# A change to a kernel

A Trainium2 kernel in raw Bass. Each change is traced through the code before it is run; then its result is given, and at the end why.

## The inputs

From the reference program:

~~~python
D_MODEL = 1024
BATCH = 1
SEQ = 1024
DEPTH = 1
DEC_BATCH = 8
DEC_SEQ = 1
PAST_LEN = 2048
PAGE_SIZE = 128
FFN_DIM = 2816
RWKV_HEADS = 8
RWKV_HEAD = 64
RWKV_DIM = RWKV_HEADS * RWKV_HEAD
DECAY_LORA = 64
ICLR_LORA = 64
GATE_LORA = 128
RWKV_PROJ = 3 * RWKV_DIM + DECAY_LORA + ICLR_LORA + GATE_LORA
LNX_EPS = 64e-5
MLA_HEADS = 8
QK_NOPE = 64
QK_ROPE = 32
V_HEAD = 64
Q_LORA = 768
KV_LORA = 256
CACHE_W = KV_LORA + QK_ROPE
MLA_SCALE = (QK_NOPE + QK_ROPE) ** -0.5
ROPE_BASE = 10000.0
Q_BLOCK = 128
MEM_TOKENS = 256
MEM_HEADS = 4
MEM_HEAD_DIM = 128
MEM_DIM = MEM_HEADS * MEM_HEAD_DIM
N_BRANCH = 3
IN_PROJ = RWKV_PROJ + Q_LORA + KV_LORA + QK_ROPE + MEM_DIM + N_BRANCH * D_MODEL
IN_SPLITS = (RWKV_PROJ,
             RWKV_PROJ + Q_LORA,
             RWKV_PROJ + Q_LORA + KV_LORA,
             RWKV_PROJ + Q_LORA + KV_LORA + QK_ROPE,
             RWKV_PROJ + Q_LORA + KV_LORA + QK_ROPE + MEM_DIM)
RMS_EPS = 1e-6
PAGE_POOL_SPARE = 4
~~~

The reference program's inputs, by name, type and shape:

~~~text
x_prompt: float32 [1, 1024, 1024]
x_sample: float32 [8, 1, 1024]
cache_mla: float32 [1, 160, 128, 288]
state_rwkv: float32 [1, 8, 8, 64, 64]
state_shift: float32 [1, 8, 1792]
cache_mem_k: float32 [1, 8, 256, 4, 128]
cache_mem_v: float32 [1, 8, 256, 4, 128]
page_table: int32 [8, 16]
mem_prompt: float32 [1, 256, 1024]
ffn1_pre: float32 [1, 1024]
ffn1_post: float32 [1, 1024]
ffn1_gate: float32 [1, 1024, 2816]
ffn1_up: float32 [1, 1024, 2816]
ffn1_down: float32 [1, 2816, 1024]
mix_pre: float32 [1, 1024]
mix_post: float32 [1, 1024]
w_in: float32 [1, 1024, 6432]
rwkv_mu: float32 [1, 1792]
rwkv_w0: float32 [1, 512]
rwkv_w2: float32 [1, 64, 512]
rwkv_a0: float32 [1, 512]
rwkv_a2: float32 [1, 64, 512]
rwkv_g2: float32 [1, 128, 512]
rwkv_k_k: float32 [1, 512]
rwkv_k_a: float32 [1, 512]
rwkv_r_k: float32 [1, 8, 64]
rwkv_lnx_g: float32 [1, 512]
rwkv_lnx_b: float32 [1, 512]
rwkv_w_o: float32 [1, 512, 1024]
mla_q_norm: float32 [1, 768]
mla_w_qb: float32 [1, 768, 768]
mla_kv_norm: float32 [1, 256]
mla_w_uk: float32 [1, 256, 8, 64]
mla_w_uv: float32 [1, 256, 8, 64]
mla_w_o: float32 [1, 512, 1024]
mem_norm: float32 [1, 1024]
mem_w_k: float32 [1, 1024, 512]
mem_w_v: float32 [1, 1024, 512]
mem_w_o: float32 [1, 512, 1024]
w_out: float32 [1, 1024, 1024]
ffn2_pre: float32 [1, 1024]
ffn2_post: float32 [1, 1024]
ffn2_gate: float32 [1, 1024, 2816]
ffn2_up: float32 [1, 1024, 2816]
ffn2_down: float32 [1, 2816, 1024]
~~~

## The kernel

This version passes the check below. Parts that the changes do not touch are left out, as marked.

~~~python
import numpy as np
import concourse.bass as bass
from concourse import mybir
from contextlib import ExitStack
F32 = mybir.dt.float32
ALU = mybir.AluOpType
ACT = mybir.ActivationFunctionType
AX = mybir.AxisListType
P = 128
D = 1024
DT = D // P
SEQ = 1024
DEC = 8
T = SEQ + DEC
NT = 3
TG = T // NT
FFN = 2816
FT = FFN // P
RMS_EPS = 1e-6
class Count:
    def __init__(self, k, name):
        self.sem = k.nc.alloc_semaphore(name=name)
        k.semaphores.append(self.sem)
        self.n = 0
    def up(self, instruction, by=1):
        instruction.then_inc(self.sem, by)
        self.n += by
        return self.n
class Kit:
    pass
def stage(program):
    def whole(k, *args, **kwargs):
        before, k.semaphores = k.semaphores, []
# ... lines 34 to 36 left out
        k.semaphores = before
# ... lines 38 to 41 left out
class InverseRms:
    def __init__(self, k, name, src, n, cols, half=1.0, second=False):
        self.k, self.src, self.n, self.cols, self.half = k, src, n, cols, half
        self.tiles = [(j, min(P, cols - j * P)) for j in range((cols + P - 1) // P)]
# ... lines 46 to 49 left out
        self.at = 3 * 512 if second else 0
        self.factor = k.psum_flat[:, self.at:self.at + cols]
        self.col = k.rms_col[:, (T // P + 1) * int(second):]
        self.act_s = Steps(k, name + "_squares", [("sq", f) for f in range(n)] + ["root"])
        self.dve_s = Steps(k, name + "_pairs", [("pair", i) for i in range(n // 2)] + ["sum", "inverse"])
        self.pe_s = Steps(k, name + "_sums", list(range(n // 2)) + ["spread"])
        self.chain = Count(k, name + "_inverse_chain")
    def columns(self, op):
        ins = op(self.col[:, 0:self.full], self.sums[:, 0:self.full, :])
# ... lines 59 to 71 left out
    def root(self, act):
        self.dve_s.wait(act, "sum")
# ... lines 74 to 79 left out
    def pairs(self, dve):
# ... lines 81 to 84 left out
    def inverse(self, dve):
        self.pe_s.wait(dve, self.n // 2 - 1)
        self.dve_s.done(self.columns(lambda out, x: self.k.nc.vector.tensor_reduce(out, x, AX.X, ALU.add)), "sum")
        self.act_s.wait(dve, "root")
        ins = self.columns(lambda out, x: self.k.nc.vector.reciprocal(out, out))
        if self.half != 1.0:
            self.chain.up(ins)
            dve.wait_ge(self.chain.sem, self.chain.n)
# ... lines 93 to 112 left out
def rms_norm(k, name, src, n, gain, dst=None, residual=None, half=1.0, cols=T, to_src=False, fetch=None):
# ... lines 114 to 119 left out
    to = src if to_src else residual
# ... lines 121 to 155 left out
def latent_norms(k, q_latent, q_gain, kv_latent, kv_gain):
    nc = k.nc
    both = [InverseRms(k, "q_norm", q_latent, QT, T), InverseRms(k, "kv_norm", kv_latent, KT, T, second=True)]
# ... lines 159 to 182 left out
class Steps:
    def __init__(self, k, name, steps, primed=False):
        self.sem = k.nc.alloc_semaphore(name=name)
        k.semaphores.append(self.sem)
        self.steps, self.per, self.primed, self.at = list(steps), len(steps), primed, 0
    def prime(self, eng):
        eng.sem_inc(self.sem, self.per)
    def done(self, ins, step):
        assert self.steps[self.at % self.per] == step, (self.steps[self.at % self.per], step)
        self.at += 1
        ins.then_inc(self.sem, 1)
    def wait(self, eng, step, it=0, before=0):
        n = self.steps.index(step) + 1 + self.per * (int(self.primed) - before)
        eng.wait_ge(self.sem, it * self.per + n)
RH, RN = 8, 64
RD = RH * RN
RT = RD // P
RPROJ = 3 * RD + 64 + 64 + 128
RPT = RPROJ // P
CH = 64
NCH = SEQ // CH
LNX_EPS = 64e-5
DECAY = float(np.exp(-0.5))
class HeadNorms:
# ... lines 207 to 209 left out
    def sum(self, j, square, groups=range(NT)):
# ... lines 211 to 216 left out
        for g in range(NT):
            ins = op(self.rows[:, grp(g)], self.k.ps[self.banks[g]][0:self.heads, 0:TG])
        return ins
    def spread(self, j, bank):
        for lo in range(0, T, 512):
            m = min(512, T - lo)
            ins = self.k.nc.tensor.matmul(self.k.psum_flat[:, 512 * bank + lo:512 * bank + lo + m],
                                          self.k.head_sel_t[:, j * P:(j + 1) * P], self.rows[:, lo:lo + m],
                                          start=True, stop=True)
        return ins
# ... lines 227 to 277 stand in the diff
        def _(sp):
            for f in range(QT + KT):
                sp.dma_start(k.B[:, f, :], k.latents[:, f, :]).then_inc(latents_landed.sem, 16)
# ... lines 281 to 471 stand in the diff
    names = "rwkvab"
    srcs = [x[:, :, SEQ:T] for x in (k.C[:, 8:12], k.C[:, 0:4], k.C[:, 12:16], k.C[:, 16:20], k.A[:, 0:4], k.A[:, 4:8])]
    srcs[1] = k.s_dec
    W = k.W[:, :, :].rearrange("p s c -> p (s c)")
    S = W[:, 0:2048].rearrange("p (i j) -> p i j", j=RN)
    tmp = W[:, 2048:4096].rearrange("p (i j) -> p i j", j=RN)
    rows = k.rwflat[0:DEC, 0:6 * RD].rearrange("p (m c) -> p m c", m=6)
    vec = W[:, 4096:4096 + 6 * 64].rearrange("p (m c) -> p m c", m=6)
    sa = W[:, 4480:4512]
    o = W[:, 4512:4544]
# ... lines 482 to 484 left out
    turned = Count(k, "vectors_turned")
# ... lines 486 to 489 left out
    chain = Count(k, "step_chain")
# ... lines 491 to 498 left out
    state = k.io["state_rwkv"][0].rearrange("b h (x i) j -> (b h x) i j", x=2)
    state_out = k.io["wkv_sample"][0].rearrange("b h (x i) j -> (b h x) i j", x=2)
    with nc.Block() as block:
        @block.sync
        def _(sp):
            sp.dma_start(S, state).then_inc(state_landed.sem, 16)
# ... lines 505 to 512 left out
            for q in range(2):
                sp.dma_start(k.io["wkv_prompt"][0, 0].rearrange("(h q) i j -> q i h j", q=2)[q],
                             k.st_rows[64 * q:64 * q + 64]).then_inc(stored.sem, 16)
            sp.wait_ge(stepped.sem, 1)
            sp.dma_start(state_out, S).then_inc(stored.sem, 16)
# ... lines 518 to 523 left out
        def _(pe):
            for m in range(6):
# ... lines 526 to 529 left out
                ins.then_inc(turned.sem, 1)
# ... lines 531 to 542 left out
        def _(act):
            nc.scalar.activation(srcs[1], srcs[1], ACT.Exp, scale=-DECAY)\
                .then_inc(decayed.sem, 1)
            for m in range(6):
                act.wait_ge(turned.sem, m + 1)
# ... lines 548 to 555 left out
        def _(dve):
            def link(ins):
                chain.up(ins)
                dve.wait_ge(chain.sem, chain.n)
# ... lines 560 to 571 left out
            nc.vector.tensor_tensor(S, S, tmp, ALU.add).then_inc(stepped.sem, 1)
            dve.wait_ge(stepped.sem, 1)
            link(nc.vector.tensor_tensor(tmp, S, over_rows(0), ALU.mult))
            nc.vector.tensor_reduce(o, tmp, AX.X, ALU.add).then_inc(stepped.sem, 1)
@stage
def rwkv_finish(k):
# ... lines 578 to 581 left out
    pe_s = Steps(k, "fin_sums", [x for j in range(RT + 1) for x in
                 ([("mean", j), ("bonus", j)] if j < RT else []) + ([("var", j - 1)] if j else [])] +
                 ["sums"] + [(m, j) for j in J for m in ("spread", "g")])
    act_s = Steps(k, "fin_functions", [("sq", j) for j in J] + ["root"] + [("g", j) for j in J])
    dve_s = Steps(k, "fin_elementwise", [x for j in J for x in [("rk", j), ("centred", j), ("bonus", j)]] + ["inverse"] +
                  [("norm", j) for j in J])
    chain = Count(k, "fin_chain")
    landed = Count(k, "g2_landed")
    g2 = k.W[:, 0, 0:RD]
    bonus, square, gate = k.A[:, 0:4], k.C[:, 4:8], k.C[:, 4:8]
    norms = HeadNorms(k)
    with nc.Block() as block:
        @block.sync
        def _(sp):
            sp.dma_start(g2, k.io["rwkv_g2"][0]).then_inc(landed.sem, 16)
# ... lines 597 to 643 left out
        def _(dve):
            def link(ins):
                chain.up(ins)
                dve.wait_ge(chain.sem, chain.n)
# ... lines 648 to 673 left out
class SplitWeights:
    def __init__(self, k, name, src, n):
        self.k, self.src, self.n = k, src, n
# ... lines 677 to 681 left out
    def load(self, sp, s, i):
        sp.dma_start(self.raw[s].rearrange("p (f c) -> p f c", f=DT), self.src(i)).then_inc(self.landed[s].sem, 16)
    def loads(self, sp):
        self.load(sp, 0, 0)
        self.load(sp, 1, 1)
        if self.n > 2:
            with sp.Fori(0, self.n // 2 - 1) as it:
                for s in range(2):
                    sp.wait_ge(self.low_made[s].sem, it + 1)
                    sp.sem_inc(self.k.settled.sem, 1)
# ... lines 692 to 708 left out
        ins = k.nc.tensor.matmul(out, parts[:, a, cols], k.XR[:, b, f, grp(g)],
                                 start=first and n == 0, stop=last and n == 2)
    return ins
MH_, RT_ = 8, 4
NOPE, ROPE, VH = 64, 32, 64
QH = NOPE + ROPE
QL, KVL = 768, 256
QT, KT = QL // P, KVL // P
# ... lines 717 to 720 left out
MEM, MH = 256, 4
# ... lines 722 to 728 left out
NQ = SEQ // P
class GroupRms:
    def __init__(self, k, name, src, sums_bank, spread_bank, over=1.0, lag=0):
        self.k, self.src, self.over = k, src, over
# ... lines 733 to 737 left out
        self.act_s = Steps(k, name + "_squares", [x for g in range(NT + lag) for x in
                                              [("sq", g, f) for f in range(DT)] * (g < NT) + [("root", g - lag)] * (g >= lag)])
        self.pool_s = Steps(k, name + "_pairs", [(g, i) for g in groups for i in range(DT // 2)])
        self.pe_s = Steps(k, name + "_sums", [x for g in range(NT + lag) for x in
                                              [("sums", g)] * (g < NT) + [("spread", g - lag)] * (g >= lag)])
        self.dve_s = Steps(k, name + "_inverse", [(m, g) for g in groups for m in ("sum", "inverse")])
# ... lines 744 to 748 left out
    def pairs(self, pool, g):
# ... lines 750 to 753 left out
    def add_up(self, pe, g):
        if g:
            self.dve_s.wait(pe, ("sum", g - 1))
        for i in range(DT // 2):
            self.pool_s.wait(pe, (g, i))
# ... lines 759 to 764 left out
        self.dve_s.done(self.k.nc.vector.tensor_reduce(self.col[:, g], self.sums, AX.X, ALU.add), ("sum", g))
    def root(self, act, g):
        self.dve_s.wait(act, ("sum", g))
# ... lines 768 to 776 left out
        for j, at in enumerate(SUB):
# ... lines 778 to 782 left out
        self.k, self.src, self.result_ready, self.over = k, src, result_ready, over
# ... lines 784 to 798 left out
        self.act_s = Steps(k, name + "_squares", steps)
        self.pool_s = Steps(k, name + "_sums", [x for x in order if x[1]])
        self.pe_s = Steps(k, name + "_columns", [(m, g) for g in range(NT) for m in ("sums", "spread")])
        self.dve_s = Steps(k, name + "_inverse", [("inverse", g) for g in range(NT)])
# ... lines 803 to 820 left out
        for j, at in enumerate(SUB):
# ... lines 822 to 835 left out
        for j, at in enumerate(SUB):
# ... lines 837 to 845 left out
        self.tiles = [k.xin[:, i, :] for i in range(n)] + [k.rs[0:DEC, 0:D]]
        self.rows = [P] * n + [DEC]
        self.bank = [k.ps[4 + b][:, :].rearrange("p (f t) -> p f t", f=4) for b in range(4)]
# ... lines 849 to 852 left out
        self.pe_s = Steps(k, "x_turned", [(i, q) for i in range(n + 1) for q in range(2)] + ["spread"])
        self.act_s = Steps(k, "x_functions", [x for i in range(n + 1) for x in
                           [("sq", i), (i, 1)] + [("high", g, f) for g in self.after(i) for f in range(DT)] +
                           (["root"] if i == n else [])])
        self.dve_s = Steps(k, "x_copies", [x for i in range(n + 1) for x in
                           [(i, 0)] + [("low", g) for g in self.after(i)]] + ["inverse"] + [("factor", g) for g in range(NT)])
# ... lines 859 to 873 left out
        for dst, x in self.k.const_loads:
# ... lines 875 to 926 left out
        for lo, hi, m in ((0, n, P), (n, n + 1, DEC)):
# ... lines 928 to 948 left out
        for lo, hi, m in ((0, n, P), (n, n + 1, DEC)):
# ... lines 950 to 962 left out
class Ffn:
    def __init__(self, k, name, w_gate, w_up, w_down, entry, slots, first_raw=None):
        self.k, self.entry, self.N = k, entry, FT // 2
        self.G = range(NT)
        U = self.U = ("gu0", "gu1", "down")
# ... lines 968 to 975 left out
        self.pe_s = Steps(k, name + "_products", self.gu_steps + self.dn_steps, primed=True)
        self.work = [("w", "gu1"), (0, 0), ("w", "down"), (0, 1), (0, 2), (1, 0), ("w", "gu0"), (1, 1), (1, 2)]
        def steps_of(kinds):
            return [s for m in self.work for s in ([m] if m[0] == "w" else [(x,) + m for x in kinds])]
        self.act_s = Steps(k, name + "_functions", steps_of(("sig", "hi")), primed=True)
        self.dve_s = Steps(k, name + "_sums", steps_of(("z", "u", "silu", "h", "lo")) + self.dn_steps, primed=True)
        self.first = Count(k, name + "_first_weights_high")
# ... lines 983 to 986 left out
    def load(self, sp, u, i):
# ... lines 988 to 1038 left out
    def gate_up(self, pe, it, ts=range(2)):
# ... lines 1040 to 1157 left out
        self.k, self.before, self.post, self.post_gain, self.next_gain = k, before, post, post_gain, next_gain
# ... lines 1159 to 1164 left out
        self.act_s = Steps(k, name + "_high", [(g, f) for g in groups for f in range(DT)])
        self.pool_s = Steps(k, name + "_added_pool", [(g, f) for g in groups for f in self.by_pool])
        self.dve_s = Steps(k, name + "_sums", [x for g in groups for x in
                           [y for f in range(DT) for y in [("norm", g, f)] + ([] if f in self.by_pool else [("add", g, f)])] +
                           [("low", g)]])
# ... lines 1170 to 1368 left out
class Project:
    def __init__(self, k, entry, vectors):
# ... lines 1371 to 1388 left out
        first = {(0, 0): 4, (0, 1): 5, (0, 2): 6, (1, 0): 7, (1, 1): 1, (1, 2): 2}
# ... lines 1390 to 1408 left out
        room = k.after_p
# ... lines 1410 to 1416 left out
    def load(self, sp, i):
# ... lines 1418 to 1424 left out
    def spill_to(self, i, g):
# ... lines 1426 to 1428 left out
        dst = {"latent": k.latents, "memory": k.mem_q}[x][:, j, grp(g)] if x != "key" else k.key_raw[:, grp(g)]
# ... lines 1430 to 1703 left out
def decode_attention(k):
    nc = k.nc
    NS, ITS = 4, DEC // 4
# ... lines 1707 to 2222 left out
    def done(self, eng):
        self.pe_l.wait(eng, self.last[-1])
# ... lines 2225 to 2270 left out
    def copy(self, act, g, s, it):
        k = self.k
        self.multiplied.wait(act, (g, s), it)
        self.copied.done(k.nc.scalar.activation(k.A[:, bass.ds(2 * it + s, 1), grp(g)],
                                                k.ps[self.bank[g, s]][:, 0:TG].rearrange("p (a t) -> p a t", a=1),
                                                ACT.Copy), (g, s))
# ... lines 2277 to 2281 left out
    def done(self, eng):
        self.multiplied.wait(eng, self.order[-1], self.its - 1)
# ... lines 2284 to 2354 left out
    def out(self, i, q):
        m = self.rows(i)
        return self.k.C[0:m, i, 4 * q * P:4 * (q + 1) * P], self.bank[2 * (i % 2) + q][0:m].rearrange("p f t -> p (f t)")
# ... lines 2358 to 2570 left out
def mla_prompt(k):
# ... lines 2572 to 2634 left out
    pe_steps = ["swap"] + [("rows", i) for i in range(NQ + 1)] + q_order
# ... lines 2636 to 2653 left out
    act_steps = hi_steps + [("k", 0, j) for j in range(2)] + [("v", 0, u) for u in range(4)] + [("exp", 0, 0), ("exp", 0, 1)]
    dve_steps = [("x", 0), ("x", 1), "swapped", "turned", "key"] + [("x", f) for f in Q6[2:]] + [("w", 0), "kept", ("w", 1)]
# ... lines 2656 to 2686 left out
    with nc.Block() as block:
# ... lines 2688 to 2743 left out
        def _(pe):
# ... lines 2745 to 2873 left out
            def output(m):
                n = 2 * m + 1
                p, quad = n // COUPLES, n // (2 * COUPLES)
                if m:
                    act_s.wait(pe, ("o", m - 1))
                if n % (2 * COUPLES) == 1:
                    act_s.wait(pe, ("v", quad, 3))
                for s in (large(n)[0], small(n)[0]):
                    at = group_at(s, n)
                    top = max(small(x)[1] if small(x)[0] == s else large(x)[1] for x in (n - 1, n))
                    for b in range(top + 1):
                        if s == large(n)[0]:
                            if b == 0:
                                act_s.wait(pe, ("t", n, 0))
                            if b == 4:
                                act_s.wait(pe, ("t", n, 1))
                        elif b == 0:
                            act_s.wait(pe, ("t", n, 2))
                        lo = P if b == top else 0
                        ins = nc.tensor.matmul(k.ps[6][rows_of(s), 256 * s + lo:256 * s + 256],
                                               k.mla_v[:, b, (2 * (p % 2) + s) * VH:(2 * (p % 2) + s + 1) * VH],
                                               k.mla_pT[:, at + b * 256 + lo:at + b * 256 + 256],
                                               start=(b == 0), stop=(b == top))
                pe_s.done(ins, ("o", m))
# ... lines 2898 to 2918 left out
        def _(act):
            def copy(out, x, step, scale=1.0):
                act_s.done(nc.scalar.activation(out, x, ACT.Copy, scale=scale), step)
# ... lines 2922 to 2998 left out
            def turned(n, u):
                s, i, b0, b1 = tiles_in(n)[u]
                pe_s.wait(act, ("t", n, u))
                at = group_at(s, n)
                dst = k.mla_pT[:, at + b0 * 256:at + b1 * 256].rearrange("p (b c) -> p b c", c=256)
                copy(dst[:, :, (i % 2) * P:(i % 2 + 1) * P],
                     k.ps[4 + unit(n, u) % 2][:, 0:(b1 - b0) * P].rearrange("p (b c) -> p b c", c=P), ("t", n, u))
# ... lines 3006 to 3187 left out
def memory(k, gain):
    nc = k.nc
    B8, M2, X2 = range(DEC), range(MTOK), range(2)
    area = k.B[:, :, :].rearrange("p a t -> p (a t)")
# ... lines 3192 to 3218 left out
    pe_steps = [("m", x) for x in range(4)] + ["q", ("K", 0), ("laid", 0), ("laid", 1), ("K", 1), ("laid", 2), ("laid", 3),
# ... lines 3220 to 3224 left out
    act_steps = ["squares", "root", "q", ("kT", 0), ("V", 0)] + [("q", h) for h in range(MH)] + [("kT", 1), ("V", 1), ("exp", 0)]
# ... lines 3226 to 3228 left out
    dve_steps = [("m", x) for x in range(4)] + ["inv", ("s", 0), ("s", 1), ("K", 0), ("s", 2), ("K", 1), ("s", 3), ("kT", 0),
# ... lines 3230 to 3241 left out
    with nc.Block() as block:
# ... lines 3243 to 3279 left out
        def _(pe):
# ... lines 3281 to 3303 left out
            def keys_turned(t):
                dve_s.wait(pe, ("K", t))
# ... lines 3306 to 3348 left out
            def output(n):
                act_s.wait(pe, ("t", n))
                if n:
                    act_s.wait(pe, ("o", n - 1))
                for t in M2:
                    ins = nc.tensor.matmul(k.ps[5][:, 0:2 * P], k.memV[:, t, n // 4 * P:(n // 4 + 1) * P],
                                           k.mem_pT[:, n % 2, t * 2 * P:(t + 1) * 2 * P], start=(t == 0), stop=(t == MTOK - 1))
                pe_s.done(ins, ("o", n))
# ... lines 3357 to 3450 left out
        def _(dve):
# ... lines 3452 to 3473 left out
            def keys(t):
                pe_s.wait(dve, ("K", t))
# ... lines 3476 to 3521 left out
            for n in range(STEPS):
# ... lines 3523 to 3535 left out
                if n == 2:
                    pe_s.wait(dve, "sum")
# ... lines 3538 to 3551 left out
def build(nc, dram, outs):
    k = Kit()
    k.nc = nc
    k.semaphores = []
    k.io = {**dram, **outs}
    with ExitStack() as ctx:
        k.ctx = ctx
        def sb(name, shape):
            return ctx.enter_context(nc.sbuf_tensor(name, shape, F32))
        base = (nc.sbuf_base + 31) // 32 * 32
        sb("area", [P, (3 * DT + 4) * T + 18 * D + 8])
        def at(name, shape, first, dtype=F32):
            return nc.alloc_sbuf_tensor_at(name, shape, dtype, offset=base + 4 * first)
        k.A, k.B, k.C = at("A", [P, DT, T], 0), at("B", [P, DT, T], DT * T), at("C", [P, FT, T], 2 * DT * T)
        k.W = at("W", [P, 2, FT * P], (2 * DT + FT) * T)
        k.XR = at("XR", [P, 2, DT, T], DT * T, R32)
        k.hidR = at("hidR", [P, 2, 2, T], 3 * DT * T, R32)
        k.wR = at("wR", [P, 3, 2, 2 * D], (3 * DT + 4) * T, R32)
        k.praw, k.pR = at("praw", [P, 2, D], (2 * DT + FT) * T), at("pR", [P, 2, 2, D], (2 * DT + FT) * T + 2 * D, R32)
        k.gateR = at("gateR", [P, 3, 2, D], (2 * DT + FT) * T, R32)
        k.w_o = at("w_o", [P, 3, 4 * P], (2 * DT + FT) * T + 6 * D)
        k.spare_w = at("spare_w", [P, 15 * RT * P], (2 * DT + FT) * T)
        k.wraw = at("wraw", [P, 3, 2 * D], (3 * DT + 4) * T + 12 * D)
        k.rs, k.sq = sb("rs", [P, T]), sb("sq", [P, 2, T])
# ... lines 3576 to 3581 stand in the diff
        k.ident, k.ones, k.headones = sb("ident", [P, P]), sb("ones", [P, P]), sb("headones", [P, P])
        k.eps_col, k.lnx_eps, k.mu_now = sb("eps", [P, 1]), sb("lnx_eps", [P, 1]), sb("mu_now", [P, 1])
        k.eps4_col = sb("eps4", [P, 1])
        k.vec = sb("vec", [P, sum(n for _, n in VECTORS)])
        shared = sb("shared", [P, 10 * CH + 2 * RT * RN])
        k.gram = shared[:, 0:2 * CH]
        k.masks = shared[:, 2 * CH:10 * CH].rearrange("p (i c) -> p i c", i=8)
        k.ST, k.st_rows = (shared[:, 10 * CH + i * RT * RN:10 * CH + (i + 1) * RT * RN].rearrange("p (h c) -> p h c", h=RT)
                           for i in range(2))
        k.inv = shared[:, 0:T]
# ... lines 3592 to 3648 left out
        k.latents = nc.dram_tensor("latents", [P, QT + KT, T], F32).ap()
        k.mem_q = nc.dram_tensor("mem_q", [P, MH, T], F32).ap()
        k.key_raw = nc.dram_tensor("key_raw", [ROPE, T], F32).ap()
# ... lines 3652 to 3706 left out
~~~

## The check

Each version is built for the chip and then run in the instruction-level simulator with its race detector on. The run must end, and the outputs must be finite and agree with the reference within bounds. A version can fail by a data race, a semaphore race, a deadlock, NaN or inf, wrong values, a read of memory that it has not written, or a refusal by the build. The simulator fills memory that was never written with NaN and refuses most reads of bytes that still belong to an earlier tile.

## Change 1, to the kernel above

~~~diff
--- before.py
+++ after.py
@@ -227,51 +227,57 @@
 @stage
 def rwkv_scan(k):
     nc = k.nc
-    nhead = [(h, q) for h in range(RT) for q in range(2)]
-    R2 = range(2)
+    R2, H4 = range(2), range(RT)
     LV = [2, 4, 8, 16, 32]
-    W0, W1 = k.W[:, 0], k.W[:, 1]
-    base = [W0, W1]
-    def view(s, at, c):
-        return base[s][:, at:at + RT * c].rearrange("p (h c) -> p h c", h=RT)
-    AR = [view(s, 0, 128) for s in R2]
-    Bt = [view(s, 512, 64) for s in R2]
-    Kt = [view(s, 768, 64) for s in R2]
-    Vt = [view(s, 1024, 64) for s in R2]
-    G1 = [view(s, 1280, 128) for s in R2]
-    G2 = [view(s, 1792, 128) for s in R2]
-    X = k.rw
-    def wide(s, i, c=64):
-        return X[:, s, i * 256:i * 256 + RT * c].rearrange("p (h c) -> p h c", h=RT)
-    Vm = [view(s, 2304, 64) for s in R2]
-    Bm = [view(s, 2560, 64) for s in R2]
-    Km = [wide(s, 0) for s in R2]
-    NT_ = [wide(s, 1) for s in R2]
-    Tm = [wide(s, 2) for s in R2]
-    TT = [wide(s, 3) for s in R2]
-    Ym = [wide(s, 4) for s in R2]
-    Wm = [wide(s, 5) for s in R2]
-    Um = [wide(s, 6) for s in R2]
-    ST = [k.ST, k.st_rows]
-    bank = [[k.ps[4 * s + b][:, :] for b in range(4)] for s in R2]
+    NP = NCH // 2
+    NU = RT * CH
+    room, work = k.spare_room, k.rwflat
+    def view(area, at, c):
+        return area[:, at:at + RT * c].rearrange("p (h c) -> p h c", h=RT)
+    def four(area, at, c):
+        return [[view(area, at + (2 * z + s) * RT * c, c) for s in R2] for z in R2]
+    def two(at):
+        return [view(work, at + s * NU, CH) for s in R2]
+    G1, G2 = four(room, 0, 2 * CH), four(room, 8 * NU, 2 * CH)
+    VB = [[room[:, 16 * NU + (2 * z + s) * 2 * NU:16 * NU + (2 * z + s + 1) * 2 * NU] for s in R2] for z in R2]
+    Vm, Bm = ([[view(VB[z][s], m * NU, CH) for s in R2] for z in R2] for m in R2)
+    Km = four(room, 24 * NU, CH)
+    TT = four(work, 0, CH)
+    Tm, NT_, Ym, Wm, Um = (two((4 + 2 * m) * NU) for m in range(5))
+    ST = [view(work, 14 * NU, CH), k.ST, k.st_rows]
+    Yb, Zb, Wb, Sb, Ob = (0, 1), (2, 3), 5, 6, 7
     def half(b, lo, c):
-        return b[:, lo:lo + RT * c].rearrange("p (h c) -> p h c", h=RT)
-    pe_s = Steps(k, "scan_products",
-                 [(m, s) for s in R2 for m in ("gram", "turned")] +
-                 [(m, s, l) for l in LV for m in ("Y", "Z") for s in R2][:-1] +
-                 [("W", 0), ("Z", 1, LV[-1]), ("U", 0), ("S", 0), ("W", 1), ("U", 1), ("O", 0), ("S", 1), ("O", 1)],
-                 primed=True)
-    act_s = Steps(k, "scan_copies",
-                  [("turned", s) for s in R2] + [("Y", s, l) for l in LV for s in R2] +
-                  [(m, s) for s in R2 for m in "WU"] + [("O", s) for s in R2], primed=True)
-    dve_s = Steps(k, "scan_masks_and_sums",
-                  [("gram", s) for s in R2] + [("first", s) for s in R2] +
-                  [("T", s, l) for l in LV for s in R2] + [("state", s) for s in R2], primed=True)
-    pool_s = Steps(k, "scan_operands", [("load", s) for s in R2] + [("level", s, l) for l in LV for s in R2])
-    load_c = Count(k, "scan_loads")
+        return k.ps[b][:, lo:lo + RT * c].rearrange("p (h c) -> p h c", h=RT)
+    def lane(t, h, q, lo=0, c=64):
+        return t[64 * q:64 * q + 64, h, lo:lo + c]
+    def now(tensor, first, c):
+        return tensor[:, first:first + RT, c * CH:(c + 1) * CH]
+    pe_steps, act_steps, dve_steps = [], [], []
+    for p in range(NP + 1):
+        a, b = 2 * p - 2, 2 * p - 1
+        this, past = p < NP, p > 0
+        pe_steps += [(m, p, 0) for m in ("g1", "g2", "g3") if this] + ([("W", a)] if past else [])
+        pe_steps += [(m, p, 0) for m in ("VB", "K") if this] + ([("U", a)] if past else [])
+        pe_steps += [(m, p, 1) for m in ("g1", "g2") if this] + ([("S", a)] if past else [])
+        pe_steps += [(m, p, 1) for m in ("g3", "VB", "K") if this]
+        act_steps += ([("W", a)] if past else []) + [(m, p, 0) for m in ("VB", "K") if this] + ([("U", a)] if past else [])
+        act_steps += [(m, p, 1) for m in ("VB", "K") if this]
+        dve_steps += [("G1", p, 0), ("G2", p, 0), ("Tm", p, 0), ("TT", p, 0), ("TmI", p, 0), ("first", p, 0),
+                      ("G1", p, 1), ("G2", p, 1)] if this else []
+        dve_steps += [("sum", a), ("state", a)] if past else []
+        dve_steps += [("Tm", p, 1), ("TT", p, 1), ("TmI", p, 1), ("first", p, 1)] if this else []
+        for i, l in enumerate(LV):
+            y = [("Y", p, s, l) for s in R2] if this else []
+            z = [("Z", p, s, l) for s in R2] if this else []
+            first = {2: [("W", b)], 4: [("S", b)]}.get(l, []) if past else []
+            second = {2: [("U", b)], 8: [("O", a)], 32: [("O", b)]}.get(l, []) if past else []
+            pe_steps += y + first + z + second
+            act_steps += y + [x for x in first if x[0] == "W"] + second
+            dve_steps += ([("sum", b), ("state", b)] if past and l == 4 else []) + ([("T", p, s, l) for s in R2] if this else [])
+    pe_s, act_s, dve_s = Steps(k, "scan_products", pe_steps), Steps(k, "scan_copies", act_steps), \
+        Steps(k, "scan_masks_and_sums", dve_steps)
+    pool_s = Steps(k, "scan_levels", [("level", p, s, l) for p in range(NP) for l in LV for s in R2])
     zeroed = Count(k, "scan_zeroed")
-    chain = Count(k, "scan_state_chain")
-    settled_at = Count(k, "scan_products_may_start")
     latents_landed = Count(k, "latents_landed")
     with nc.Block() as block:
         @block.sync
@@ -281,191 +287,246 @@
             sp.wait_ge(latents_landed.sem, 16 * (QT + KT))
         @block.gpsimd
         def _(pool):
-            nc.gpsimd.memset(ST[0][:, :, :], 0.0).then_inc(zeroed.sem, 1)
-            with pool.Fori(0, NCH // 2) as it:
-                for s in R2:
-                    pe_s.wait(pool, ("O", s), it, before=1)
-                    dve_s.wait(pool, ("state", s), it, before=1)
-                    at = bass.ds((it * 2 + s) * CH, CH)
-                    for src, dst in ((k.A[:, 0:4, at], AR[s][:, :, 0:64]), (k.C[:, 8:12, at], AR[s][:, :, 64:128]),
-                                     (k.A[:, 4:8, at], Bt[s]), (k.C[:, 12:16, at], Kt[s]),
-                                     (k.C[:, 16:20, at], Vt[s])):
-                        nc.gpsimd.tensor_copy(dst, src).then_inc(load_c.sem, 1)
-                    pool.wait_ge(load_c.sem, it * 10 + 5 * s + 5)
-                    pool_s.done(nc.gpsimd.tensor_copy(k.decay_now[:, s:s + 1, :],
-                                                      k.chunk_decay[:, bass.ds(it * 2 + s, 1), :]), ("load", s))
-                for l in LV:
+            nc.gpsimd.memset(ST[0], 0.0).then_inc(zeroed.sem, 1)
+            for p in range(NP):
+                for i, l in enumerate(LV):
                     for s in R2:
-                        dve_s.wait(pool, ("gram", s), it)
-                        if l > 2:
-                            pe_s.wait(pool, ("Y", s, l // 2), it)
-                        pool_s.done(nc.gpsimd.tensor_tensor(NT_[s], G1[s][:, :, 0:64], k.level_mask[l], ALU.mult),
-                                    ("level", s, l))
+                        if i == 0:
+                            dve_s.wait(pool, ("G1", p, s))
+                            if p:
+                                pe_s.wait(pool, ("Y", p - 1, s, LV[-1]))
+                        else:
+                            pe_s.wait(pool, ("Y", p, s, LV[i - 1]))
+                        pool_s.done(nc.gpsimd.tensor_tensor(NT_[s], G1[p % 2][s][:, :, 0:CH], k.level_mask[l], ALU.mult),
+                                    ("level", p, s, l))
         @block.tensor
         def _(pe):
-            pe_s.prime(pe)
-            pe.wait_ge(zeroed.sem, 1)
-            def settled():
-                pe.sem_inc(settled_at.sem, 1)
-            def mm(out, lhsT, rhs, start=True, stop=True, q=0):
+            def both(op):
+                for h in H4:
+                    for q in R2:
+                        ins = op(h, q)
+                return ins
+            def mm(out, lhsT, rhs, start=True, stop=True):
                 return nc.tensor.matmul(out, lhsT, rhs, start=start, stop=stop)
-            def lane(t, h, q, lo=0, c=64):
-                return t[64 * q:64 * q + 64, h, lo:lo + c]
-            with pe.Fori(0, NCH // 2) as it:
-                def carried_in(s):
-                    if s == 1:
-                        dve_s.wait(pe, ("state", 0), it)
+            def gram(p, s, m):
+                c = 2 * p + s
+                at = slice(c * CH, (c + 1) * CH)
+                bt, kt, kn = now(k.A, 4, c), now(k.C, 12, c), now(k.A, 0, c)
+                b = ("g1", "g2", "g3").index(m)
+                if s:
+                    dve_s.wait(pe, (("G1", "G2", "Tm")[b], p, 0))
+                elif p:
+                    if m == "g3":
+                        dve_s.wait(pe, ("T", p - 1, 0, LV[-1]))
                     else:
-                        dve_s.wait(pe, ("state", 1), it, before=1)
-                    act_s.wait(pe, ("turned", s), it)
-                    settled()
-                    for h, q in nhead:
-                        out = lane(half(bank[s][0], 0, 64), h, q)
-                        mm(out, lane(AR[s], h, q), lane(ST[s], h, q), stop=False)
-                        ins = mm(out, lane(G2[s], h, q), lane(Vm[s], h, q), start=False)
-                    pe_s.done(ins, ("W", s))
-                def solved(s):
-                    act_s.wait(pe, ("W", s), it)
-                    dve_s.wait(pe, ("T", s, LV[-1]), it)
-                    settled()
-                    for h, q in nhead:
-                        ins = mm(lane(half(bank[s][1], 0, 64), h, q), lane(TT[s], h, q), lane(Wm[s], h, q))
-                    pe_s.done(ins, ("U", s))
-                def state(s):
-                    act_s.wait(pe, ("U", s), it)
-                    settled()
-                    for h, q in nhead:
-                        out = lane(half(bank[s][3], 0, 64), h, q)
-                        mm(out, lane(Bm[s], h, q), lane(Um[s], h, q), stop=False)
-                        ins = mm(out, lane(Km[s], h, q), lane(Vm[s], h, q), start=False)
-                    pe_s.done(ins, ("S", s))
-                def rest(s):
-                    solved(s)
-                    state(s)
-                def output(s, pairs):
-                    for h in pairs:
-                        for q in range(2):
-                            o = lane(half(bank[s][2], 0, 64), h, q)
-                            mm(o, lane(ST[s], h, q), lane(AR[s], h, q, 64), stop=False)
-                            mm(o, lane(Um[s], h, q), lane(G1[s], h, q, 64), start=False, stop=False)
-                            ins = mm(o, lane(Vm[s], h, q), lane(G2[s], h, q, 64), start=False)
-                    return ins
-                for s in R2:
-                    b = bank[s]
-                    pool_s.wait(pe, ("load", s), it)
-                    act_s.wait(pe, ("O", s), it, before=1)
-                    dve_s.wait(pe, ("state", s), it, before=1)
-                    settled()
-                    for h, q in nhead:
-                        mm(lane(half(b[0], 0, 128), h, q, 0, 128), lane(Bt[s], h, q), lane(AR[s], h, q, 0, 128))
-                    for h, q in nhead:
-                        mm(lane(half(b[1], 0, 128), h, q, 0, 128), lane(Kt[s], h, q), lane(AR[s], h, q, 0, 128))
-                    for h, q in nhead:
-                        ins = mm(lane(half(b[2], 0, 64), h, q), lane(AR[s], h, q), lane(Bt[s], h, q))
-                    pe_s.done(ins, ("gram", s))
-                    for src, dst in ((Vt[s], half(b[3], 0, 64)), (Bt[s], half(b[3], 256, 64)), (Kt[s], half(b[2], 256, 64))):
-                        if src is Kt[s]:
-                            dve_s.wait(pe, ("gram", s), it)
-                            settled()
-                        for h, q in nhead:
-                            ins = mm(lane(dst, h, q), lane(src, h, q), k.ident[64 * q:64 * q + 64, 64 * q:64 * q + 64])
-                    pe_s.done(ins, ("turned", s))
+                        act_s.wait(pe, ("Y", p - 1, 1, LV[-1]))
+                if m == "g3":
+                    ins = both(lambda h, q: mm(lane(half(b, 0, CH), h, q), lane(kn, h, q), lane(bt, h, q)))
+                else:
+                    left = bt if m == "g1" else kt
+                    ins = both(lambda h, q: mm(k.ps[b][64 * q:64 * q + 64, h * 2 * CH:(h + 1) * 2 * CH]
+                                               .rearrange("p (a t) -> p a t", a=2), lane(left, h, q),
+                                               k.scan_ar[64 * q:64 * q + 64, h:h + 25:24, at]))
+                pe_s.done(ins, (m, p, s))
+            def turned(p, s, m):
+                c = 2 * p + s
+                if s:
+                    act_s.wait(pe, (m, p, 0))
+                elif p:
+                    if m == "VB":
+                        dve_s.wait(pe, ("T", p - 1, 1, LV[-1]))
+                    else:
+                        act_s.wait(pe, (m, p - 1, 1))
+                for n, src in enumerate((now(k.C, 16, c), now(k.A, 4, c)) if m == "VB" else (now(k.C, 12, c),)):
+                    dst = half(3 if m == "VB" else 4, n * NU, CH)
+                    ins = both(lambda h, q: mm(lane(dst, h, q), lane(src, h, q),
+                                               k.ident[64 * q:64 * q + 64, 64 * q:64 * q + 64]))
+                pe_s.done(ins, (m, p, s))
+            def carried_in(c):
+                z, s = c // 2 % 2, c % 2
+                if c:
+                    dve_s.wait(pe, ("state", c - 1))
+                else:
+                    pe.wait_ge(zeroed.sem, 1)
+                act_s.wait(pe, ("VB", c // 2, s))
+                dve_s.wait(pe, ("G2", c // 2, s))
+                kn, out = now(k.A, 0, c), half(Wb, 0, CH)
+                for h in H4:
+                    for q in R2:
+                        mm(lane(out, h, q), lane(kn, h, q), lane(ST[c % 3], h, q), stop=False)
+                    for q in R2:
+                        ins = mm(lane(out, h, q), lane(G2[z][s], h, q), lane(Vm[z][s], h, q), start=False)
+                pe_s.done(ins, ("W", c))
+            def solved(c):
+                z, s = c // 2 % 2, c % 2
+                act_s.wait(pe, ("W", c))
+                dve_s.wait(pe, ("T", c // 2, s, LV[-1]))
+                pe_s.done(both(lambda h, q: mm(lane(half(Wb, NU, CH), h, q), lane(TT[z][s], h, q), lane(Wm[s], h, q))), ("U", c))
+            def state(c):
+                z, s = c // 2 % 2, c % 2
+                act_s.wait(pe, ("U", c))
+                act_s.wait(pe, ("K", c // 2, s))
+                if c:
+                    dve_s.wait(pe, ("state", c - 1))
+                out = half(Sb, 0, CH)
+                for h in H4:
+                    for q in R2:
+                        mm(lane(out, h, q), lane(Bm[z][s], h, q), lane(Um[s], h, q), stop=False)
+                    for q in R2:
+                        ins = mm(lane(out, h, q), lane(Km[z][s], h, q), lane(Vm[z][s], h, q), start=False)
+                pe_s.done(ins, ("S", c))
+            def output(c, pairs):
+                z, s = c // 2 % 2, c % 2
+                r, out = now(k.C, 8, c), half(Ob, 0, CH)
+                if 0 in pairs:
+                    act_s.wait(pe, ("U", c))
+                    if c:
+                        act_s.wait(pe, ("O", c - 1))
+                for h in pairs:
+                    for q in R2:
+                        mm(lane(out, h, q), lane(ST[c % 3], h, q), lane(r, h, q), stop=False)
+                    for q in R2:
+                        mm(lane(out, h, q), lane(Um[s], h, q), lane(G1[z][s], h, q, CH), start=False, stop=False)
+                    for q in R2:
+                        ins = mm(lane(out, h, q), lane(Vm[z][s], h, q), lane(G2[z][s], h, q, CH), start=False)
+                if RT - 1 in pairs:
+                    pe_s.done(ins, ("O", c))
+            def inner(p, s, l):
+                i = LV.index(l)
+                pool_s.wait(pe, ("level", p, s, l))
+                dve_s.wait(pe, ("T", p, s, LV[i - 1]) if i else ("first", p, s))
+                if i == 0:
+                    dve_s.wait(pe, ("G2", p, 1))
+                pe_s.done(both(lambda h, q: mm(lane(half(Yb[s], 0, CH), h, q), lane(NT_[s], h, q), lane(Tm[s], h, q))),
+                          ("Y", p, s, l))
+            def outer(p, s, l):
+                z = p % 2
+                act_s.wait(pe, ("Y", p, s, l))
+                if l == LV[0]:
+                    act_s.wait(pe, ("VB", p, 1))
+                    dve_s.wait(pe, ("first", p, 1))
+                if l < LV[-1]:
+                    both(lambda h, q: mm(lane(half(Zb[s], 0, CH), h, q), lane(TT[z][s], h, q), lane(Ym[s], h, q)))
+                pe_s.done(both(lambda h, q: mm(lane(half(Zb[s], NU, CH), h, q), lane(Ym[s], h, q), lane(TT[z][s], h, q))),
+                          ("Z", p, s, l))
+            for p in range(NP + 1):
+                a, b = 2 * p - 2, 2 * p - 1
+                this, past = p < NP, p > 0
+                if this:
+                    for m in ("g1", "g2", "g3"):
+                        gram(p, 0, m)
+                if past:
+                    carried_in(a)
+                if this:
+                    turned(p, 0, "VB")
+                    turned(p, 0, "K")
+                if past:
+                    solved(a)
+                if this:
+                    gram(p, 1, "g1")
+                    gram(p, 1, "g2")
+                if past:
+                    state(a)
+                if this:
+                    gram(p, 1, "g3")
+                    turned(p, 1, "VB")
+                    turned(p, 1, "K")
                 for l in LV:
-                    for s in R2:
-                        b = bank[s]
-                        pool_s.wait(pe, ("level", s, l), it)
+                    if this:
+                        inner(p, 0, l)
+                        inner(p, 1, l)
+                    if past:
                         if l == 2:
-                            dve_s.wait(pe, ("first", s), it)
+                            carried_in(b)
+                        elif l == 4:
+                            state(b)
                         else:
-                            dve_s.wait(pe, ("T", s, l // 2), it)
-                        settled()
-                        for h, q in nhead:
-                            ins = mm(lane(half(b[0], 0, 64), h, q), lane(NT_[s], h, q), lane(Tm[s], h, q))
-                        pe_s.done(ins, ("Y", s, l))
-                    for s in R2:
-                        b = bank[s]
-                        act_s.wait(pe, ("Y", s, l), it)
-                        settled()
-                        if l < LV[-1]:
-                            for h, q in nhead:
-                                mm(lane(half(b[1], 0, 64), h, q), lane(TT[s], h, q), lane(Ym[s], h, q))
-                        for h, q in nhead:
-                            ins = mm(lane(half(b[1], 256, 64), h, q), lane(Ym[s], h, q), lane(TT[s], h, q))
-                        pe_s.done(ins, ("Z", s, l))
-                        if (s, l) == (0, LV[-1]):
-                            carried_in(0)
-                rest(0)
-                output(0, range(0, 2))
-                carried_in(1)
-                output(0, range(2, 3))
-                solved(1)
-                pe_s.done(output(0, range(3, 4)), ("O", 0))
-                state(1)
-                pe_s.done(output(1, range(4)), ("O", 1))
+                            output(*{8: (a, (2,)), 16: (b, (0,)), 32: (b, (2,))}[l])
+                    if this:
+                        outer(p, 0, l)
+                        outer(p, 1, l)
+                    if past:
+                        if l == 2:
+                            solved(b)
+                        else:
+                            output(*{4: (a, (0, 1)), 8: (a, (3,)), 16: (b, (1,)), 32: (b, (3,))}[l])
         @block.scalar
         def _(act):
-            act_s.prime(act)
-            with act.Fori(0, NCH // 2) as it:
-                for s in R2:
-                    b = bank[s]
-                    pe_s.wait(act, ("turned", s), it)
-                    nc.scalar.activation(Vm[s], half(b[3], 0, 64), ACT.Copy)
-                    nc.scalar.activation(Bm[s], half(b[3], 256, 64), ACT.Copy)
-                    act_s.done(nc.scalar.activation(Km[s], half(b[2], 256, 64), ACT.Copy), ("turned", s))
+            def copy(out, x, step):
+                pe_s.wait(act, step)
+                act_s.done(nc.scalar.activation(out, x, ACT.Copy), step)
+            for p in range(NP + 1):
+                a, b, z = 2 * p - 2, 2 * p - 1, p % 2
+                this, past = p < NP, p > 0
+                def turned(s):
+                    copy(VB[z][s], k.ps[3], ("VB", p, s))
+                    copy(Km[z][s], half(4, 0, CH), ("K", p, s))
+                def out(c):
+                    copy(k.C[:, 0:4, c * CH:(c + 1) * CH], half(Ob, 0, CH), ("O", c))
+                if past:
+                    copy(Wm[0], half(Wb, 0, CH), ("W", a))
+                if this:
+                    turned(0)
+                if past:
+                    copy(Um[0], half(Wb, NU, CH), ("U", a))
+                if this:
+                    turned(1)
                 for l in LV:
-                    for s in R2:
-                        pe_s.wait(act, ("Y", s, l), it)
-                        act_s.done(nc.scalar.activation(Ym[s], half(bank[s][0], 0, 64), ACT.Copy), ("Y", s, l))
-                for s in R2:
-                    b = bank[s]
-                    pe_s.wait(act, ("W", s), it)
-                    act_s.done(nc.scalar.activation(Wm[s], half(b[0], 0, 64), ACT.Copy), ("W", s))
-                    pe_s.wait(act, ("U", s), it)
-                    act_s.done(nc.scalar.activation(Um[s], half(b[1], 0, 64), ACT.Copy), ("U", s))
-                for s in R2:
-                    b = bank[s]
-                    pe_s.wait(act, ("O", s), it)
-                    act_s.done(nc.scalar.activation(k.C[:, 0:4, bass.ds((it * 2 + s) * CH, CH)],
-                                                    half(b[2], 0, 64), ACT.Copy), ("O", s))
+                    if this:
+                        for s in R2:
+                            copy(Ym[s], half(Yb[s], 0, CH), ("Y", p, s, l))
+                    if past:
+                        if l == 2:
+                            copy(Wm[1], half(Wb, 0, CH), ("W", b))
+                            copy(Um[1], half(Wb, NU, CH), ("U", b))
+                        if l == 8:
+                            out(a)
+                        if l == 32:
+                            out(b)
         @block.vector
         def _(dve):
-            dve_s.prime(dve)
-            with dve.Fori(0, NCH // 2) as it:
-                for s in R2:
-                    b = bank[s]
-                    pe_s.wait(dve, ("gram", s), it)
-                    pool_s.wait(dve, ("load", s), it)
-                    nc.vector.tensor_tensor(G1[s], half(b[0], 0, 128), k.gram_mask, ALU.mult)
-                    nc.vector.tensor_tensor(G2[s], half(b[1], 0, 128), k.gram_mask, ALU.mult)
-                    dve_s.done(nc.vector.tensor_tensor(Tm[s], half(b[2], 0, 64), k.first_mask, ALU.mult),
-                               ("gram", s))
-                for s in R2:
-                    dve_s.wait(dve, ("gram", s), it)
-                    nc.vector.tensor_tensor(TT[s], G1[s][:, :, 0:64], k.first_mask_t, ALU.mult).then_inc(chain.sem, 1)
-                    dve.wait_ge(chain.sem, it * 6 + 2 * s + 1)
-                    nc.vector.tensor_tensor(Tm[s], Tm[s], k.ident4, ALU.add).then_inc(chain.sem, 1)
-                    dve.wait_ge(chain.sem, it * 6 + 2 * s + 2)
-                    dve_s.done(nc.vector.tensor_tensor(TT[s], TT[s], k.ident4, ALU.add), ("first", s))
-                for l in LV:
-                    for s in R2:
-                        pe_s.wait(dve, ("Z", s, l), it)
-                        if l == 2:
-                            dve_s.wait(dve, ("first", s), it)
-                        else:
-                            dve_s.wait(dve, ("T", s, l // 2), it)
+            def state(c):
+                new = ST[(c + 1) % 3]
+                pe_s.wait(dve, ("S", c))
+                dve_s.done(nc.vector.tensor_tensor(new, ST[c % 3], half(Sb, 0, CH), ALU.add), ("sum", c))
+                dve_s.wait(dve, ("sum", c))
+                dve_s.done(nc.vector.tensor_tensor(new, new, k.chunk_decay[:, c, :].unsqueeze(2).to_broadcast([P, RT, RN]),
+                                                   ALU.mult), ("state", c))
+                dve_s.wait(dve, ("state", c))
+            for p in range(NP + 1):
+                a, b, z = 2 * p - 2, 2 * p - 1, p % 2
+                this, past = p < NP, p > 0
+                def masked(s):
+                    pe_s.wait(dve, ("g1", p, s))
+                    dve_s.done(nc.vector.tensor_tensor(G1[z][s], half(0, 0, 2 * CH), k.gram_mask, ALU.mult), ("G1", p, s))
+                    pe_s.wait(dve, ("g2", p, s))
+                    dve_s.done(nc.vector.tensor_tensor(G2[z][s], half(1, 0, 2 * CH), k.gram_mask, ALU.mult), ("G2", p, s))
+                def first(s):
+                    pe_s.wait(dve, ("g3", p, s))
+                    dve_s.done(nc.vector.tensor_tensor(Tm[s], half(2, 0, CH), k.first_mask, ALU.mult), ("Tm", p, s))
+                    dve_s.wait(dve, ("G1", p, s))
+                    dve_s.done(nc.vector.tensor_tensor(TT[z][s], G1[z][s][:, :, 0:CH], k.first_mask_t, ALU.mult), ("TT", p, s))
+                    dve_s.wait(dve, ("Tm", p, s))
+                    dve_s.done(nc.vector.tensor_tensor(Tm[s], Tm[s], k.ident4, ALU.add), ("TmI", p, s))
+                    dve_s.wait(dve, ("TT", p, s))
+                    dve_s.done(nc.vector.tensor_tensor(TT[z][s], TT[z][s], k.ident4, ALU.add), ("first", p, s))
+                if this:
+                    masked(0)
+                    first(0)
+                    masked(1)
+                if past:
+                    state(a)
+                if this:
+                    first(1)
+                for i, l in enumerate(LV):
+                    if past and l == 4:
+                        state(b)
+                    for s in R2 if this else ():
+                        pe_s.wait(dve, ("Z", p, s, l))
+                        dve_s.wait(dve, ("T", p, s, LV[i - 1]) if i else ("first", p, s))
                         if l < LV[-1]:
-                            nc.vector.tensor_tensor(Tm[s], Tm[s], half(bank[s][1], 0, 64), ALU.add)
-                        dve_s.done(nc.vector.tensor_tensor(TT[s], TT[s], half(bank[s][1], 256, 64), ALU.add),
-                                   ("T", s, l))
-                for s in R2:
-                    pe_s.wait(dve, ("S", s), it)
-                    nc.vector.tensor_tensor(ST[1 - s][:, :, :], ST[s][:, :, :], half(bank[s][3], 0, 64), ALU.add)\
-                        .then_inc(chain.sem, 1)
-                    dve.wait_ge(chain.sem, it * 6 + s + 5)
-                    dve_s.done(nc.vector.tensor_tensor(ST[1 - s][:, :, :], ST[1 - s][:, :, :],
-                                                       k.decay_now[:, s, :].unsqueeze(2).to_broadcast([P, RT, RN]),
-                                                       ALU.mult), ("state", s))
-                    dve_s.wait(dve, ("state", s), it)
+                            nc.vector.tensor_tensor(Tm[s], Tm[s], half(Zb[s], 0, CH), ALU.add)
+                        dve_s.done(nc.vector.tensor_tensor(TT[z][s], TT[z][s], half(Zb[s], NU, CH), ALU.add), ("T", p, s, l))
 @stage
 def rwkv_sample_step(k):
     nc = k.nc
@@ -3576,6 +3637,8 @@
         k.t3 = k.sq[:, :, :].rearrange("p a t -> p (a t)")[:, 0:NT * TG].rearrange("p (g t) -> p g t", g=NT)
         k.t6 = k.sq[:, :, :].rearrange("p a t -> p (a t)").rearrange("p (g t) -> p g t", g=2 * NT)
         k.t9 = [k.t6[:, i, :] for i in range(2 * NT)] + [k.rs[:, grp(g)] for g in range(NT)]
+        k.scan_ar = at("scan_ar", [P, 2 * DT + DT + RT, T], 0)
+        k.spare_room = at("spare_room", [P, 7168], (2 * DT + FT) * T)
         k.xin = at("xin", [P, SEQ // P, D], 3 * DT * T)
         k.after_p = at("after_p", [P, T + 1 + RPT * (2 * DEC + 1) + RD], (2 * DT + FT) * T + 6 * D)
         k.lora_w = k.after_p[:, T + 1 + RPT * (2 * DEC + 1):]
~~~

### Trace

1. The diff, hunk by hunk.
   - Scan set-up: per-chunk copies (`AR`, `Bt`, `Kt`, `Vt`) go. `G1`, `G2`, `VB`, `Km` go to `k.spare_room`; `TT`, `Tm`, `NT_`, `Ym`, `Wm`, `Um`, `ST[0]` go to `k.rwflat`. `ST` has three slots. Banks: g1/Y0 0, g2/Y1 1, g3/Z0 2, VB/Z1 3, K 4, W and U 5, S 6, O 7. The step lists are unrolled and unprimed.
   - Pool: one memset and the level masks remain.
   - PE, ACT, DVE: `Fori` becomes a Python loop of NP + 1 = 9 trips, with pair p's inversion mixed with the carried work of a = 2p-2, b = 2p-1.
   - `build`: aliases `scan_ar` and `spare_room`.

2. Do the aliases reach the right bytes? `scan_ar` has 16 + 8 + 4 = 28 tiles from 0. `h:h+25:24` gives tiles h and h+24; A begins at 0 and C at 16, so these are A[h] and C[8+h], the old two halves of `AR`. At h = 3 the slice ends at 28, in bounds. The rhs is [64, 2, 64] and the output is 128 columns viewed as (2, 64), so shapes agree. The step skips B, which the latents DMAs fill.

3. Does `spare_room` fit? It starts at 38T = 39216 and ends at 46384 floats; the area holds 28896 + 18432 + 8 = 47336. The layout's last piece, `Km`, ends at 28·256 = 7168, exactly its width. It overlaps `after_p`, which starts 6144 in, over its first 1024 columns; the vectors at T + 1 = 1033 and `lora_w` at 1271 are untouched. Use of those first columns by the stages before is in left-out lines.

4. Does `work` fit? `Um` ends at 14·256 = 3584 and `ST[0]` at 3840. The old code reached 1792 in each of two rows of `k.rw`. The declared width of `rwflat` is left out, so this remains open without evidence of a fault.

5. Do the `done` assertions match? For p = 1 the PE issues g1, g2, g3 of (1,0), W0, VB, K, U0, g1, g2 of (1,1), S0, g3, VB, K. Level 2 gives Y, Y, W1, Z, Z, U1; level 4 gives Y, Y, S1, Z, Z; O0 finishes at 8 and O1 at 32, where pair 3 is issued. The list reads the same. ACT runs W0, VB, K, U0, VB, K, then Y, Y, W1, U1, with O0 at 8 and O1 at 32. DVE runs masked(0), first(0), masked(1), state(0), first(1), with state(1) before level 4. At p = 0 only pair work exists, at p = 8 only carried work; both agree.

6. Can the queues lock? DVE's state(a) needs S(a), which needs ACT's U(a), which needs PE's U(a), ahead of it on the PE queue. g1(p,1) before S(a) needs only G1(p,0). first(1) needs g3(p,1), which the PE issues after S(a) without waiting on state(a). Level 2's Z waits for first(p,1), W(b) for state(a): both reachable. State(b) sits on DVE before T of level 4, and S(b) on PE comes after Y(4), which needs T of level 2 only. No cycle.

7. PSUM reuse, banks 0 to 3. g1(p,1) waits for G1(p,0). Y at level 2 waits for G2(p,1), which counts G1(p,1) too. Could Y(4) overwrite bank 0 under ACT? It waits for T(2), which follows Z(2), which followed ACT's Y(2). g1(p+1,0) and g2(p+1,0) wait for ACT's Y(p,1,32). Bank 2: the first Z waits for first(p,1), hence Tm(p,1); g3(p+1,0) waits for T(p,0,32). Bank 3: Z1 waits for VB(p,1), and the next VB waits for T(p,1,32). All close.

8. Banks 4 to 7. K waits for ACT's previous K. W(c) waits for state(c-1), whose S waited for ACT's U(c-1), so bank 5 is quiet. S(c) waits for state(c-1), which includes the sum's read. O(c) waits for ACT's O(c-1).

9. Accumulation: W, S and O now open q = 0 and q = 1 groups together in one bank. The Trainium skill's PSUM page makes the cleared zone bank × written quadrants; q = 0 writes partitions 0-63, q = 1 writes 64-127, so neither clears the other. The next h begins only after this h's sums finish, and clearing bits leaves data. Row tiles differ but so do quadrants, so no collision.

10. State rotation: state(c) writes `ST[(c+1) % 3]`, whose last reader is output(c-2). For c = 3 (p = 2, level 4), output(1) ended at p = 1, level 32, before S(3) on the in-order PE queue. Final c = 15 writes `ST[1]`, which is `k.ST`, the slot that held the old final state. Is `ST[0]` zero before use? W(0) waits for `zeroed`, and DVE's sum(0) follows S(0).

11. Double buffers. G1 of p overwrites that of p-2, last read by O at p-1, level 32; g1(p) is later on the PE. TT, VB and Km follow the same course. Single buffers: Um[1] is rewritten after U(b) at p+1, past O(b). Ym waits for PE's Y(l), issued after Z of the earlier level; the tensor-engine page gives matmuls program-order completion. NT_ waits for the Y that read it. Tm's unmarked add precedes the marked TT add on strict-FIFO DVE, which the PSUM page states of that queue.

12. Semaphores: each Steps semaphore has a single incrementing engine, unprimed, with distinct steps; PE totals 8·30 + 16·4 = 304. Removed waits on copies lose their purpose, because A and C inputs stay unwritten in this block; ACT's output copies go to C[0:4], which the PE does not read. Decay reads `chunk_decay[:, c, :]` directly. Pool touches SBUF only; DVE has one PSUM input per instruction. `k.ps[3]` goes to ACT unsliced; what kind of object that is lies in left-out lines.

13. Weighing: values, order and banks close. The riskiest new access is `ST[c % 3]` read late by output(b), closed by `pe_s.wait(dve, ("S", c))` ahead of the overwriting sum. Residual doubt lies in the width of `rwflat`, the unsliced bank, and earlier tenants of `spare_room`. The forecast is a pass.

Verdict before the run: it passes the check (chance of passing: 75 in 100).

### Result

The version read memory that it had not written, or went out of bounds.

~~~text
RuntimeError: Attempt to read data for sbuf tensor scan_ar_62 (id: 22) accessed memory that's potentially conflicting with
  - A_49 (line 3625, 
~~~

## Trying a fix

The message says that a read through `scan_ar_62` meets bytes conflicting with `A_49`; 3625 is printed beside A, and the rest is cut. `scan_ar` is placed at offset 0, where `k.A` begins. In `gram`, the g1 and g2 matmuls take `k.scan_ar[..., h:h + 25:24, at]`, tile h of A and tile 8 + h of C. The block never writes `scan_ar`; its operands were likely written under the names `k.A` and `k.C`, so those bytes still belong to them. Step 2 checked addresses only. The repair tried here reads each half under its owner's name. One matmul cannot name two tensors, so each becomes two, filling columns 0-63 and 64-127. `spare_room` and the `rwflat` views are written by this block before they are read, so they stay.

~~~diff
--- before.py
+++ after.py
@@ -311,6 +311,5 @@
             def gram(p, s, m):
                 c = 2 * p + s
-                at = slice(c * CH, (c + 1) * CH)
-                bt, kt, kn = now(k.A, 4, c), now(k.C, 12, c), now(k.A, 0, c)
+                bt, kt, kn, r = now(k.A, 4, c), now(k.C, 12, c), now(k.A, 0, c), now(k.C, 8, c)
                 b = ("g1", "g2", "g3").index(m)
                 if s:
@@ -325,7 +324,7 @@
                 else:
                     left = bt if m == "g1" else kt
-                    ins = both(lambda h, q: mm(k.ps[b][64 * q:64 * q + 64, h * 2 * CH:(h + 1) * 2 * CH]
-                                               .rearrange("p (a t) -> p a t", a=2), lane(left, h, q),
-                                               k.scan_ar[64 * q:64 * q + 64, h:h + 25:24, at]))
+                    for n, right in enumerate((kn, r)):
+                        ins = both(lambda h, q: mm(lane(half(b, 0, 2 * CH), h, q, n * CH), lane(left, h, q),
+                                                   lane(right, h, q)))
                 pe_s.done(ins, (m, p, s))
             def turned(p, s, m):
@@ -3638,5 +3637,4 @@
         k.t6 = k.sq[:, :, :].rearrange("p a t -> p (a t)").rearrange("p (g t) -> p g t", g=2 * NT)
         k.t9 = [k.t6[:, i, :] for i in range(2 * NT)] + [k.rs[:, grp(g)] for g in range(NT)]
-        k.scan_ar = at("scan_ar", [P, 2 * DT + DT + RT, T], 0)
         k.spare_room = at("spare_room", [P, 7168], (2 * DT + FT) * T)
         k.xin = at("xin", [P, SEQ // P, D], 3 * DT * T)
~~~

Every g1 and g2 operand now has the name `k.A` or `k.C`, as the old copies read them. Both column halves are complete single matmuls, so a later start clears bits but no data, and the step is still marked on the last matmul. Step counts and waits do not change. The remaining risk is a second fault that the stop hid: earlier tenants under `spare_room`, or the interleaved q groups. A pass is likely. Chance of passing: 82 in 100.

The patched version passed the check.

The pass confirms that these reads, made under `k.A` and `k.C`, are accepted; the patched version was not run on a chip. It adds no wait and leaves the computed values the same. By the printed addresses the joint operand already named the intended bytes, so the patch only quiets the check. It gives up the joint operand: g1 and g2 take 16 matmuls each per chunk, where 8 served. "One matmul cannot name two tensors" is false: one moving operand cannot. That A and C were written under those names was guessed from left-out lines.

## Why change 1 failed

The check's text states the rule: most reads of bytes that still belong to an earlier tile are refused. Before the change, Pool's `tensor_copy` read the inputs as `k.A` and `k.C` and wrote `AR`, which the matmuls then read. After it, the g1 and g2 matmuls read the same inputs as `k.scan_ar`, a tensor that no printed line writes.

By the code, `A` and `scan_ar` both start at `base`, `C` starts at tile 16 of `scan_ar`, and all three have rows of T floats, so a chip would fetch the intended values; only the checker objects. The failing version was not run on a chip.

The trace in hindsight. Step 2 asked too little: "Do the aliases reach the right bytes?" It rightly proved the tile arithmetic, 16 + 8 = 24 and h = 3 ending at 28, and took the right address as enough. Who writes those bytes, and under which name, was never asked for `scan_ar`.

The printed code gave the warning. `at` calls `nc.alloc_sbuf_tensor_at` with its own name each time, the scan only reads `k.scan_ar`, and it takes other inputs through `k.A` and `k.C`. The check states the refusal. `spare_room` is the useful contrast: the scan writes `G1`, `G2`, `VB` and `Km` there before reading them under that name, and the patched version keeps it.

Step 13 is where the trace was wrong: it ranked `ST[c % 3]` as the riskiest new access, did not list `scan_ar` among its residual doubts, and forecast a pass. The recounted figures hold: 47336, 46384, 7168, 3840 and 304.

To carry over. When a change adds a fixed-address tensor over existing ones and only reads it, check under which allocation the bytes were written; correct addresses do not satisfy this checker, whereas reads under the existing tensors' own names passed here.
